# A change to a kernel

A Trainium2 kernel in raw Bass. Each change is traced through the code before it is run; then its result is given, and at the end why.

## The inputs

From the reference program:

~~~python
D_MODEL = 1024
BATCH = 1
SEQ = 512
DEPTH = 2
P_DIM = 256
N_EVEN = (DEPTH + 1) // 2
N_ODD = DEPTH // 2
EPS = 1e-6
A_HEADS = 8
A_HEAD_DIM = 128
A_WIDTH = A_HEADS * A_HEAD_DIM
A_CHUNK = 64
B_HEADS = 16
B_HEAD_DIM = 64
B_WIDTH = B_HEADS * B_HEAD_DIM
B_RANK_W = 64
B_RANK_A = 64
B_LN_EPS = 64e-5
RW_SLAB = 3 * B_WIDTH + B_RANK_W + B_RANK_A
EV_WIDTH = A_WIDTH + B_WIDTH
EV_IN = 3 * A_WIDTH + RW_SLAB + EV_WIDTH
C_HEADS = 8
C_HEAD_DIM = 64
C_WIDTH = C_HEADS * C_HEAD_DIM
C_BLOCK = 256
C_TOPK = 3
C_QCHUNK = 16
D_BLOCKS = 8
D_BLOCK_DIM = 128
D_WIDTH = D_BLOCKS * D_BLOCK_DIM
D_CONV = 4
LRU_C = 8.0
OD_WIDTH = C_WIDTH + D_WIDTH
OD_IN = 3 * C_WIDTH + D_WIDTH + OD_WIDTH
kernel_name = 'hybrid_hgrn2_rwkv7_moba_rglru_trunk'
~~~

The reference program's inputs, by name, type and shape:

~~~text
x: float32 [1, 512, 1024]
p: float32 [2, 1, 512, 256]
ev_norm: float32 [1, 1024]
ev_w_in: float32 [1, 1024, 8320]
ev_w_out: float32 [1, 2048, 1024]
hg_lb_logits: float32 [1, 1024]
hg_norm: float32 [1, 1024]
rw_mu: float32 [1, 3200]
rw_w0: float32 [1, 1024]
rw_w2: float32 [1, 64, 1024]
rw_a0: float32 [1, 1024]
rw_a2: float32 [1, 64, 1024]
rw_k_k: float32 [1, 1024]
rw_k_a: float32 [1, 1024]
rw_r_k: float32 [1, 1024]
rw_ln_g: float32 [1, 1024]
rw_ln_b: float32 [1, 1024]
od_norm: float32 [1, 1024]
od_w_in: float32 [1, 1024, 4096]
od_w_out: float32 [1, 1536, 1024]
lru_conv_w: float32 [1, 4, 1024]
lru_conv_b: float32 [1, 1024]
lru_wa: float32 [1, 8, 128, 128]
lru_ba: float32 [1, 1024]
lru_wx: float32 [1, 8, 128, 128]
lru_bx: float32 [1, 1024]
lru_lambda: float32 [1, 1024]
ple_proj: float32 [2, 256, 1024]
ple_gate: float32 [2, 1024, 1024]
ple_norm: float32 [2, 1024]
final_norm: float32 [1024]
~~~

## The kernel

This version passes the check below. Parts that the changes do not touch are left out, as marked.

~~~python
from contextlib import ExitStack
import numpy as np
import concourse.bass as bass
from concourse import mybir
F32 = mybir.dt.float32
F32R = mybir.dt.float32r
U8 = mybir.dt.uint8
ALU = mybir.AluOpType
ACT = mybir.ActivationFunctionType
T = 512
D = 1024
P = 128
KC = D // P
CH = 4
L = T // CH
# ... lines 16 to 22 left out
OD_ROUNDS = 4
TILES = 8
# ... lines 25 to 31 left out
U_ODD = U_PRJ1 + 4
U_OUT1 = U_ODD + 2 * TILES * OD_ROUNDS
U_GAT1 = U_OUT1 + 3 * KC
N_UNITS = U_GAT1 + 2 * KC
ODD_OUTPUTS = (0, 1, 2, 4, 5, 6, 7, 8, 9, 3, 10, 11)
SLOTS = 4
# ... lines 38 to 40 left out
CW0, CW1, CW2, CW3, CONV_B, BA, BX, LAM, CNEG, CPOS = range(10)
N_OD, N_ODP = 8, 10
PER_ROUND = dict(
    w_hi=1, w_ready=1, units_done=1,
    x_added=8, sq_ready=8, sq_summed=7, sq_used=1, ln_done=1, rstd=1, hn_ready=8, hi_ready=8, h_ready=8,
    p_hi=2, p_ready=2, prj_evac=4, gate_z=8, gate_sig=8, gate_mul=8, y_hi=1, y_split=1,
# ... lines 47 to 49 left out
    hg_state=3, hg_o=1, hg_sq=1, hg_ssq=1, hg_ln=1, hg_rstd=1, hg_n=1, hg_y=1,
    rw_wx=1, rw_ax=1, rw_sw=1, rw_av=1, rw_ksq=1, rw_ssq=1, rw_prep=3, rw_rk=1, rw_m1=1, rw_ln=1, rw_rn=1,
    rw_bon=1, rw_bonus=1, rw_exp=2, rw_kk=2, rw_ops=4, rw_tr=4, rw_tok=4, rw_reset=1,
    rw_qk=3, rw_masked=5, rw_pt=10, rw_pa=10, rw_pb=10, rw_n=10, rw_x=12,
    rw_g=1, rw_ge=1, rw_uw=2, rw_ua=1, rw_ub=1, rw_mr=1, rw_nu=1, rw_np=1, rw_mt=1, rw_rp=1, rw_c=6, rw_z=6, rw_s=6, rw_yc=1,
    rw_dsq=1, rw_var=1, rw_lnv=1, rw_rstd=1, rw_norm=2, rw_y=1,
    ofree0=4, ofree1=4, cur_o=1, o_sig=3, o_gate=3, mo_vt=1, mo_vtok=1, mo_s=8, mo_mask=8, mo_max=8, mo_neg=8, mo_exp=8, mo_inv=8, mo_p=8,
    mo_tr=8, mo_pt=8, mo_pv=4, mo_y=1,
    conv_pad=1, ru_conv=8, cneg_set=1, ru_r_mm=2, ru_i_mm=2, ru_r=2, ru_i=2, ru_th=2, ru_clamp=2, ru_a=2, ru_u1=2, ru_u2=2, ru_d=2, ru_e=2,
    ru_ix=2, ru_b=2, ru_h=2, ru_y=2,
)
def count(name, r, j=0):
    value = r * PER_ROUND[name] + j + 1
    assert not isinstance(value, int) or value > 0, (name, r, j)
    return value
def tile_unit(i, j):
    if isinstance(i, int) and i == 0:
        return 2 * {3: 0, 0: 1, 1: 2, 2: 3}.get(j, j)
    if isinstance(i, int) and i == EV_ROUNDS:
        return EV_UNITS - 2
    return i * 2 * TILES + 2 * j
def bank_turn(i, j):
    if j % 2 and isinstance(i, int) and i == 0:
        return {3: 0, 1: 1, 5: 2, 7: 3}[j]
    if j % 2 and isinstance(i, int) and i == EV_ROUNDS:
        return 0
    return j // 2
def freed(i, j):
    return count(f"free{j % 2}", i, bank_turn(i, j))
def trunk(nc, xT, pT, wall, par_e, par_o, gains, w2a2, lru_w, masks, out):
    ctx = ExitStack()
    with ctx:
        def sb(name, shape, dt=F32):
            return ctx.enter_context(nc.sbuf_tensor(name, shape, dt))
        sem = {n: ctx.enter_context(nc.semaphore(n)) for n in PER_ROUND}
        raw_loaded = [ctx.enter_context(nc.semaphore(f"raw_loaded{i}")) for i in range(SLOTS)]
        x_loaded = [ctx.enter_context(nc.semaphore(f"x_loaded{i}")) for i in range(4)]
        masks_loaded = ctx.enter_context(nc.semaphore("masks_loaded"))
        x_again = ctx.enter_context(nc.semaphore("x_again"))
        const_loaded = ctx.enter_context(nc.semaphore("const_loaded"))
        w2_loaded = ctx.enter_context(nc.semaphore("w2_loaded"))
# ... lines 91 to 95 left out
        w_raw = sb("w_raw", [P, SLOTS, 4 * P])
        w_hi = sb("w_hi", [P, SLOTS, 4, P], F32R)
        w_lo = sb("w_lo", [P, SLOTS, 4, P], F32R)
        h_split = sb("h_split", [P, 2 * KC, T], F32R)
# ... lines 100 to 111 left out
        bank = [psum[:, n, :] for n in range(8)]
# ... lines 113 to 172 left out
        og = place(3 * T).rearrange("p (r t) -> p r t", r=3)
        osig = place(3 * T).rearrange("p (r t) -> p r t", r=3)
        xd = place(2 * (T + 8)).rearrange("p (r t) -> p r t", r=2)
        xc = place(2 * T).rearrange("p (r t) -> p r t", r=2)
        u_r, u_i, u_th, u_1, u_2 = ((place(T), place(T)) for _ in range(5))
        lru_slot = place(4 * P).rearrange("p (k t) -> p k t", k=4)
        cneg = place(2)
        cur_o = place(2 * N_ODP).rearrange("p (k b) -> p k b", b=2)
# ... lines 181 to 204 left out
        def _(sp):
# ... lines 206 to 212 left out
            def load_unit(g, slot):
                sp.dma_start(w_raw[:, slot, :], wall[bass.ds(g * SLOTS + slot, 1), :, :]).then_inc(raw_loaded[slot], 16)
            for slot in range(SLOTS):
                load_unit(0, slot)
            sp.dma_start(masks_in, masks[0]).then_inc(masks_loaded, 16)
            with sp.Fori(1, N_UNITS // SLOTS) as g:
                for slot in range(SLOTS):
                    sp.wait_ge(sem["w_ready"], count("w_ready", g * SLOTS + slot - SLOTS))
                    load_unit(g, slot)
            for slot in range(N_UNITS % SLOTS):
                g = N_UNITS // SLOTS
                sp.wait_ge(sem["w_ready"], count("w_ready", (g - 1) * SLOTS + slot))
                load_unit(g, slot)
            for c in range(KC):
                sp.wait_ge(sem["hn_ready"], count("hn_ready", 4, c))
# ... lines 228 to 230 left out
        def _(pool):
            def split_unit(g, slot, first=False):
                u = g * SLOTS + slot
                pool.wait_ge(raw_loaded[slot], 16 * (g + 1))
                if not first:
                    pool.wait_ge(sem["units_done"], count("units_done", u - SLOTS))
# ... lines 237 to 239 left out
                pool.tensor_tensor(w_lo[:, slot, :, :], w_raw[:, slot, :],
                                          w_hi[:, slot, :, :].bitcast(F32).rearrange("p k n -> p (k n)"), ALU.subtract).then_inc(sem["w_ready"], 1)
            for slot in range(SLOTS):
                split_unit(0, slot, first=True)
            with pool.Fori(1, N_UNITS // SLOTS) as g:
                for slot in range(SLOTS):
                    split_unit(g, slot)
            for slot in range(N_UNITS % SLOTS):
                split_unit(N_UNITS // SLOTS, slot)
        @block.tensor
        def _(pe):
            def mm(o, lhsT, rhs, start=True, stop=True):
                return pe.matmul(o, lhsT, rhs, start=start, stop=stop, skip_group_check=True)
            def split_products(o, slot, j, hi, lo, start, stop):
                mm(o, w_hi[:, slot, j, :], hi, start, False)
                mm(o, w_hi[:, slot, j, :], lo, False, False)
                return mm(o, w_lo[:, slot, j, :], hi, False, stop)
            def half_tile(r, j, half, unit0, free, first_free, stage=None):
                o = bank[j % 2][:, :]
                if half == 0 and not first_free:
                    pe.wait_ge(sem[f"{free}{j % 2}"], count(f"{free}{j % 2}", r, j // 2 - 1))
                slot = (unit0 + 2 * j + half) % SLOTS
                pe.wait_ge(sem["w_ready"], r * 2 * TILES + unit0 + 2 * j + half + 1)
                for k in range(4):
                    c = 4 * half + k
                    if stage is not None:
                        pe.wait_ge(sem["h_ready"], count("h_ready", stage, c))
                    last = split_products(o, slot, k, h_split[:, c, :], h_split[:, KC + c, :], c == 0, c == KC - 1)
                last.then_inc(sem["units_done"], 1)
            def tile(r, j, unit0, free, first_free, stage=None):
                half_tile(r, j, 0, unit0, free, first_free, stage)
                half_tile(r, j, 1, unit0, free, first_free, stage)
            def part_tile(i, j, first, end, stage=None):
                o = bank[j % 2][:, :]
                turn = bank_turn(i, j)
                if first == 0:
                    if turn:
                        pe.wait_ge(sem[f"free{j % 2}"], count(f"free{j % 2}", i, turn - 1))
                    elif not (isinstance(i, int) and i == 0):
                        pe.wait_ge(sem[f"free{j % 2}"], count(f"free{j % 2}", i - 1, 3))
                for c in range(first, end):
                    u = tile_unit(i, j) + c // 4
                    slot = (u if isinstance(i, int) else 2 * j + c // 4) % SLOTS
                    if c % 4 == 0 or c == first:
                        pe.wait_ge(sem["w_ready"], u + 1)
                    if stage is not None:
                        pe.wait_ge(sem["h_ready"], count("h_ready", stage, c))
                    last = split_products(o, slot, c % 4, h_split[:, c, :], h_split[:, KC + c, :], c == 0, c == KC - 1)
                    if c % 4 == 3:
                        last.then_inc(sem["units_done"], 1)
# ... lines 290 to 294 left out
            def embed(layer, m, unit0, banks):
                pe.wait_ge(sem["p_ready"], count("p_ready", layer, 1))
                pe.wait_ge(sem["w_ready"], count("w_ready", unit0 + m))
                for n in range(2):
                    for c in range(2):
                        last = split_products(bank[banks[n]], (unit0 + m) % SLOTS, 2 * n + c, h_split[:, p_slot[layer] + c, :],
                                              h_split[:, KC + p_slot[layer] + c, :], c == 0, c == 1)
                last.then_inc(sem["units_done"], 1)
            def is_first(r):
                return isinstance(r, int) and r == 0
            def low_rank(r):
                pe.wait_ge(w2_loaded, (r + 1) * 32)
                if is_first(r):
# ... lines 308 to 329 left out
            def token_rows(r, n, head):
# ... lines 331 to 336 left out
                elif n == 1:
# ... lines 338 to 344 left out
                for p in range(4):
# ... lines 346 to 348 left out
                    elif n == 3:
# ... lines 350 to 359 left out
            def products(r):
                pe.wait_ge(sem["rw_ops"], count("rw_ops", r, 2))
                if not is_first(r):
# ... lines 363 to 366 left out
            def key_products(r, half):
                if half == 0:
                    pe.wait_ge(sem["rw_masked"], count("rw_masked", r, 2))
                    pe.wait_ge(sem["rw_ops"], count("rw_ops", r, 3))
                for p in (2 * half, 2 * half + 1):
                    last = scores(r, k_t, p)
                if half:
                    last.then_inc(sem["rw_qk"], 1)
            def turned_products(r):
                pe.wait_ge(sem["rw_bonus"], count("rw_bonus", r))
                if not is_first(r):
# ... lines 378 to 475 left out
            def hg_values(r):
                pe.wait_ge(sem["free0"], freed(r, 4))
                pe.wait_ge(sem["hg_masked"], count("hg_masked", r, 0))
                for c in range(CH):
                    last = pe.transpose(H0[:, c * L:(c + 1) * L], hv[:, c * L:(c + 1) * L], ident)
                last.then_inc(sem["hg_vt"], 1)
            def hg_level(r, lvl):
# ... lines 483 to 488 left out
                elif lvl > 2:
                    pe.wait_ge(sem["hg_masked"], count("hg_masked", r, lvl - 2))
                keys = hk if lvl == 0 else kr[:, lvl % 4, :]
                for c in range(CH):
# ... lines 493 to 499 left out
            def hg_diagonal(r):
                pe.wait_ge(sem["hg_masked"], count("hg_masked", r, 5))
                for c in range(CH):
# ... lines 503 to 506 left out
            def hg_keys(r):
# ... lines 508 to 510 left out
                for c in range(CH - 1):
                    last = pe.transpose(H0[:, c * L:(c + 1) * L], kr[:, 3, c * L:(c + 1) * L], ident)
                last.then_inc(sem["hg_kt"], 1)
            def hg_changes(r):
                pe.wait_ge(sem["hg_ktok"], count("hg_ktok", r))
                for c in range(CH - 1):
                    last = mm(H0[:, c * L:(c + 1) * L], h_ktok[:, c * L:(c + 1) * L], h_vtok[:, c * L:(c + 1) * L])
                last.then_inc(sem["hg_kv"], 1)
            def hg_outputs(r):
                pe.wait_ge(sem["hg_masked"], count("hg_masked", r, 7))
                for c in range(CH):
                    at = slice(c * L, (c + 1) * L)
                    mm(H1[:, at], h_vtok[:, at], attn[:, at], c == 0, c == 0)
                for c in range(1, CH):
# ... lines 525 to 531 left out
            def even_round(i, head=True, pair=True):
                r = i - 1
                first = is_first(i)
# ... lines 535 to 562 left out
                if pair and not is_first(r):
# ... lines 564 to 658 left out
            def out_projection(stage, unit0, n_chunks, y_from):
                ring = lambda c: (c - n_chunks) % 8
                for c in range(n_chunks - 4):
                    pe.wait_ge(sem["y_split"], count("y_split", 0, y_from + c))
                    for half in range(2):
                        if stage == 2 and c == 0 and half == 1:
                            pe.wait_ge(sem["mo_y"], count("mo_y", OD_ROUNDS - 1))
                        u = unit0 + 2 * c + half
                        pe.wait_ge(sem["w_ready"], count("w_ready", u))
                        for k in range(4):
                            last = split_products(bank[4 * half + k], u % SLOTS, k, h_split[:, ring(c), :],
                                                  h_split[:, KC + ring(c), :], c == 0, False)
                        last.then_inc(sem["units_done"], 1)
                for n in range(KC):
                    u = unit0 + 2 * (n_chunks - 4) + n
                    pe.wait_ge(sem["w_ready"], count("w_ready", u))
                    for k in range(4):
                        c = n_chunks - 4 + k
                        if n == 0:
                            pe.wait_ge(sem["y_split"], count("y_split", 0, y_from + c))
                        last = split_products(bank[n], u % SLOTS, k, h_split[:, ring(c), :], h_split[:, KC + ring(c), :],
                                              False, k == 3)
                    last.then_inc(sem["units_done"], 1)
            def gate_projection(stage, unit0):
                for c in range(4):
                    pe.wait_ge(sem["h_ready"], count("h_ready", stage, c))
                    for half in range(2):
                        u = unit0 + 2 * c + half
                        pe.wait_ge(sem["w_ready"], count("w_ready", u))
                        for k in range(4):
                            n = 4 * half + k
                            if c == 0 and n < 7:
                                pe.wait_ge(sem["x_added"], count("x_added", stage - 1, n + 1))
                            elif c == 0:
                                pe.wait_ge(sem["ln_done"], count("ln_done", stage))
                            last = split_products(bank[(n + 1) % 8], u % SLOTS, k, h_split[:, c, :], h_split[:, KC + c, :],
                                                  c == 0, False)
                        last.then_inc(sem["units_done"], 1)
                        if c == 0 and half == 0:
                            sumsq(stage, bank[0])
                for n in range(KC):
                    u = unit0 + 8 + n
                    pe.wait_ge(sem["w_ready"], count("w_ready", u))
                    for k in range(4):
                        if n == 0:
                            pe.wait_ge(sem["h_ready"], count("h_ready", stage, 4 + k))
                        last = split_products(bank[(n + 1) % 8], u % SLOTS, k, h_split[:, 4 + k, :], h_split[:, KC + 4 + k, :],
                                              False, k == 3)
                    last.then_inc(sem["units_done"], 1)
# ... lines 708 to 710 left out
            out_projection(0, U_OUT0, 2 * KC, 0)
# ... lines 712 to 721 left out
            def mo_values(r):
                pe.wait_ge(sem["ofree1"], count("ofree1", r, 1))
                if not (isinstance(r, int) and r == 0):
                    pe.wait_ge(sem["mo_pt"], count("mo_pt", r - 1, 7))
                for c in range(CH):
                    last = pe.transpose(bank[4][:, c * L:(c + 1) * L], mv[:, c * L:(c + 1) * L], ident)
                last.then_inc(sem["mo_vt"], 1)
            def mo_scores(r, qt):
# ... lines 730 to 732 left out
                elif not (isinstance(r, int) and r == 0):
                    pe.wait_ge(sem["ru_i"], count("ru_i", r - 1, 1))
                pe.wait_ge(sem["ofree1"], count("ofree1", r, 0))
                pe.wait_ge(sem["ofree0"], count("ofree0", r, 1))
# ... lines 737 to 743 left out
            def mo_transposes(r, n):
                qt = n // 2
                pe.wait_ge(sem["mo_p"], count("mo_p", r, n))
                if n:
                    pe.wait_ge(sem["mo_pt"], count("mo_pt", r, n - 1))
# ... lines 749 to 753 left out
            def mo_output(r, qt):
                pe.wait_ge(sem["mo_pt"], count("mo_pt", r, 2 * qt + 1))
                if qt == 0 and not (isinstance(r, int) and r == 0):
                    pe.wait_ge(sem["mo_y"], count("mo_y", r - 1))
# ... lines 758 to 762 left out
                last.then_inc(sem["mo_pv"], 1)
            def ru_gates(r, b):
                pe.wait_ge(sem["ru_conv"], count("ru_conv", r, 4 * b + 3))
                if b == 0:
                    pe.wait_ge(lru_loaded, (r + 1) * 16)
                    if not (isinstance(r, int) and r == 0):
                        pe.wait_ge(sem["ru_i"], count("ru_i", r - 1, 0))
# ... lines 770 to 774 left out
            def odd_round(i):
                first = isinstance(i, int) and i == 0
                for j in range(4):
                    tile(i, j, U_ODD, "ofree", first and j < 2, 2 if first and j == 0 else None)
                ru_gates(i, 0)
                mo_scores(i, 0)
                mo_values(i)
                for qt in range(CH):
                    half_tile(i, 4 + qt, 0, U_ODD, "ofree", False)
                    if qt:
                        mo_output(i, qt - 1)
                    if qt + 1 < CH:
                        mo_scores(i, qt + 1)
                    mo_transposes(i, 2 * qt)
                    half_tile(i, 4 + qt, 1, U_ODD, "ofree", False)
                    mo_transposes(i, 2 * qt + 1)
                ru_gates(i, 1)
                mo_output(i, CH - 1)
# ... lines 793 to 802 stand in the diff
        def _(act):
            def f(o, i, func, bias=0.0, scale=1.0, **kw):
                return act.activation(o, i, func, bias=bias, scale=scale, **kw)
            def tile_done(r, j, unit0=None):
                act.wait_ge(sem["units_done"], (tile_unit(r, j) if unit0 is None else r * 2 * TILES + unit0 + 2 * j) + 2)
            def is_first(r):
                return isinstance(r, int) and r == 0
            def squares(stage, c):
                if stage:
                    act.wait_ge(sem["x_added"], count("x_added", stage - 1, c))
                    if c == 0:
                        act.wait_ge(sem["sq_used"], count("sq_used", stage - 1))
                if c >= 3:
                    act.wait_ge(sem["sq_summed"], count("sq_summed", stage, c - 3))
                f(sq[:, c % 2, :] if c else sq_sum, x[:, c, :], ACT.Square).then_inc(sem["sq_ready"], 1)
            def root(stage, o):
                act.preload_act_table_set("natural_log_exp_and_others")
                act.wait_ge(sem["sq_used"], count("sq_used", stage))
# ... lines 821 to 823 left out
            def high_half(stage, c):
                act.wait_ge(sem["hn_ready"], count("hn_ready", stage, c))
                f(h_split[:, c, :], hn[:, c % 2, :], ACT.Copy).then_inc(sem["hi_ready"], 1)
            def split_embedding(layer, units_before):
                act.wait_ge(p_loaded, 16 * (layer + 1))
                act.wait_ge(sem["units_done"], units_before)
                for c in range(2):
                    f(h_split[:, p_slot[layer] + c, :], p_raw[:, c, :], ACT.Copy).then_inc(sem["p_hi"], 1)
            def embedding_tiles(layer, m, unit0, banks):
                act.wait_ge(sem["units_done"], unit0 + m + 1)
                for n in range(2):
                    last = f(prj[:, 2 * m + n, :], bank[banks[n]], ACT.Copy)
                last.then_inc(sem["prj_evac"], 1)
            def output_high(unit0, n_chunks, y_from, rows, c):
                if c == 0:
                    act.wait_ge(sem["units_done"], EV_UNITS if unit0 == U_OUT0 else unit0)
                elif c == 6:
                    act.wait_ge(sem["units_done"], unit0)
                if c >= 8:
                    act.wait_ge(sem["units_done"], unit0 + 2 * (c - 7))
                f(h_split[:, (c - n_chunks) % 8, :], y[:, rows[c], :], ACT.Copy).then_inc(sem["y_hi"], 1)
# ... lines 845 to 860 left out
            def level_copies(r, lvl):
# ... lines 862 to 867 left out
                elif lvl == 3 and not is_first(r):
                    act.wait_ge(sem["hg_kt"], count("hg_kt", r - 1))
                keys = hk if lvl == 1 else kr[:, (lvl - 1) % 4, :]
                f(halves(qp[:, lvl % 4, :], m)[0], halves(qp[:, (lvl - 1) % 4, :], m)[0], ACT.Copy).then_inc(sem["hg_even"], 1)
                f(halves(kr[:, lvl % 4, :], m)[1], halves(keys, m)[1], ACT.Copy).then_inc(sem["hg_even"], 1)
            def shifted(i, n, j):
                tile_done(i, j)
                if n == 0:
                    act.wait_ge(sem["cur_e"], count("cur_e", i))
                    if is_first(i):
# ... lines 878 to 880 left out
                else:
                    act.wait_ge(sem[f"free{(j - 1) % 2}"], freed(i, j - 1))
                f(shift[:, 1:T + 1], bank[j % 2][:, :], ACT.Copy, scale=cur_e[:, MU_K + n:MU_K + n + 1]).then_inc(sem["shifted"], 1)
            def token_rows(r, n):
                act.wait_ge(sem["rw_tr"], count("rw_tr", r, n))
                if n == 3:
                    f(ga.rearrange("p g r e s t -> p (g r e) s t")[:, :, 1, :], bank[0].rearrange("p (c t) -> p c t", t=64),
                      ACT.Copy).then_inc(sem["rw_tok"], 1)
                    return
                dst = (v_tok, rw_m[:, :, :, 2, :], rw_m[:, :, :, 3, :])[n]
                f(dst, bank[1 if n == 0 else 0].rearrange("p (c e t) -> p e c t", e=2, c=4), ACT.Copy).then_inc(sem["rw_tok"], 1)
            def inverse_pt(r, lvl, grp):
                act.wait_ge(sem["rw_pt"], count("rw_pt", r, 2 * (lvl - 1) + grp))
                dst, src = inverse_views(lvl, grp, 0)
                f(dst, src, ACT.Copy).then_inc(sem["rw_pa"], 1)
            def value_rows(r):
                act.wait_ge(sem["rw_g"], count("rw_g", r))
                f(ga.rearrange("p g r e s t -> p g (r e) s t")[:, :, :, 0, :],
                  psum[:, 2:4, 0:256].rearrange("p g (n t) -> p g n t", t=64), ACT.Copy).then_inc(sem["rw_ge"], 1)
            def solved_rows(r):
                act.wait_ge(sem["rw_uw"], count("rw_uw", r, 0))
                f(uw_at[:, 0:T].rearrange("p (q n) -> p q n", q=2), psum[:, 4:6, 0:256], ACT.Copy).then_inc(sem["rw_ua"], 1)
            def transitions(r):
                act.wait_ge(sem["rw_mr"], count("rw_mr", r))
                for e in range(2):
                    last = f(by_parity(m_t[rows[e], :, rows[e]]),
                             psum[rows[e], 6:8, :].rearrange("p g (c s t) -> p g c s t", c=4, s=2)[:, :, :, 1, :], ACT.Copy)
# ... lines 908 to 917 left out
            def even_round(i, head=True, pair=True):
                r = i - 1
                high = lambda c: output_high(U_OUT0, 2 * KC, 0, range(2 * KC), c)
# ... lines 921 to 923 left out
                if is_first(i):
                    tile_done(0, 3)
                    act.wait_ge(sem["zeroed"], count("zeroed", 0))
                    f(shift[:, 1:T + 1], bank[1][:, :], ACT.Copy, scale=mu_lr[:, 0:1]).then_inc(sem["lr_shift"], 1)
                    act.wait_ge(sem["free1"], freed(0, 3))
                    f(lr[0:64, :], lr[0:64, :], ACT.Tanh).then_inc(sem["lr_ready"], 1)
                if pair:
                    act.wait_ge(sem["cur_r"], count("cur_r", r))
                    act.wait_ge(sem["rw_wx"], count("rw_wx", r))
                    f(e_neg[:, :, 1:RL + 1], R0[:, :].rearrange("p (c t) -> p c t", c=RC), ACT.Sigmoid, bias=cur_r[:, W0:W0 + 1]).then_inc(sem["rw_sw"], 1)
                    act.wait_ge(sem["rw_ax"], count("rw_ax", r))
                    f(w_a, R1[:, :], ACT.Sigmoid, bias=cur_r[:, A0:A0 + 1]).then_inc(sem["rw_av"], 1)
# ... lines 936 to 951 left out
                    if not is_first(r):
                        out_scale(r - 1)
                if not head:
                    tile_done(i, 3)
                    act.wait_ge(sem["free1"], freed(i - 1, 3))
                    f(sig_a, bank[1][:, :], ACT.Sigmoid).then_inc(sem["sig_gb"], 1)
# ... lines 958 to 960 left out
                if head:
                    tile_done(i, 0)
                    f(sig_b, bank[0][:, :], ACT.Sigmoid).then_inc(sem["sig_q"], 1)
                if pair:
                    if is_first(r):
                        act.wait_ge(sem["zeroed"], count("zeroed", 0))
                    f(xinv.rearrange("p r (n t) -> p (r n) t", t=64), ident64.unsqueeze(1).to_broadcast([P, RC, RL]),
                      ACT.Copy).then_inc(sem["rw_reset"], 1)
                if head:
                    tile_done(i, 1)
                    if pair and not is_first(r):
                        act.wait_ge(sem["free1"], freed(i - 1, 3))
                    f(sig_a, bank[1][:, :], ACT.Sigmoid).then_inc(sem["sig_f"], 1)
                    act.wait_ge(sem["free0"], freed(i, 0))
                    f(sig_b, bank[1][:, :], ACT.Sigmoid, scale=-1.0).then_inc(sem["free1"], 1)
                    tile_done(i, 2)
                    act.wait_ge(sem["fk"], count("fk", i, 0))
                    f(sig_a, bank[0][:, :], ACT.Sigmoid).then_inc(sem["sig_ga"], 1)
                if pair:
                    token_rows(r, 0)
                    token_rows(r, 1)
                    for lvl in range(1, 6):
# ... lines 983 to 986 left out
                        elif lvl == 4:
                            value_rows(r)
                    if head:
                        tile_done(i, 3)
                        act.wait_ge(sem["free0"], freed(i, 2))
                        f(sig_a, bank[1][:, :], ACT.Sigmoid).then_inc(sem["sig_gb"], 1)
# ... lines 993 to 1001 left out
                if head:
# ... lines 1003 to 1007 left out
                    f(hv, bank[0][:, :], ACT.Copy).then_inc(sem["free0"], 1)
                    level_copies(i, 4)
                    act.wait_ge(sem["hg_vt"], count("hg_vt", i))
                    f(h_vtok, H0[:, :], ACT.Copy).then_inc(sem["hg_vtok"], 1)
# ... lines 1012 to 1021 left out
                if head:
# ... lines 1023 to 1028 left out
                    f(h_ktok[:, 0:3 * L], H0[:, 0:3 * L], ACT.Copy).then_inc(sem["hg_ktok"], 1)
# ... lines 1030 to 1039 left out
            def output_sums(stage, unit_end):
# ... lines 1041 to 1045 left out
                act.wait_ge(sem["units_done"], unit_end)
                for c in range(4, KC):
                    high_half(stage + 1, c)
            def gates(stage, between=None):
                for n in range(KC):
# ... lines 1051 to 1053 left out
                    f(sg[:, n % 2, :], sg[:, n % 2, :], ACT.Sigmoid).then_inc(sem["gate_sig"], 1)
# ... lines 1055 to 1061 left out
            for c in range(6, 2 * KC):
                if c == 2 * KC - 1:
                    act.wait_ge(sem["rw_y"], count("rw_y", EV_ROUNDS - 1))
                output_high(U_OUT0, 2 * KC, 0, range(2 * KC), c)
# ... lines 1066 to 1072 left out
            act.wait_ge(sem["units_done"], U_ODD)
# ... lines 1074 to 1085 left out
            def transposed(i, n):
                w = (n // 2 + 1) * L
                act.wait_ge(sem["mo_tr"], count("mo_tr", i, n))
                if n >= 2:
                    act.wait_ge(sem["mo_pv"], count("mo_pv", i, n // 2 - 1))
                f(prob_t[:, n % 2, 0:w], bank[4][:, 0:w], ACT.Copy).then_inc(sem["mo_pt"], 1)
            def lru_input(i, b):
                if not is_first(i):
                    act.wait_ge(sem["ru_conv"], count("ru_conv", i - 1, 4 * b + 3))
                f(xd[:, b, 3:T + 3], bank[0][:, :], ACT.Copy).then_inc(sem["ofree0"], 1)
            def lru_scales(r):
                act.wait_ge(sem["cneg_set"], count("cneg_set", r))
                for b in range(2):
                    act.wait_ge(sem["ru_th"], count("ru_th", r, b))
                    f(u_r[b], u_r[b], ACT.Exp, scale=cneg[:, b:b + 1]).then_inc(sem["ru_a"], 1)
                    f(u_1[b], u_th[b], ACT.Ln, bias=bias[:, 3:4]).then_inc(sem["ru_u1"], 1)
                    act.wait_ge(sem["ru_clamp"], count("ru_clamp", r, b))
                    f(u_2[b], u_2[b], ACT.Ln).then_inc(sem["ru_u2"], 1)
            def lru_roots(r):
# ... lines 1105 to 1110 stand in the diff
                if not is_first(i):
                    act.wait_ge(sem["ru_i_mm"], count("ru_i_mm", i - 1, 1))
                act.dma_start(lru_slot, lru_w[i] if isinstance(i, int) else lru_w[bass.ds(i, 1), :, :, :]).then_inc(lru_loaded, 16)
                tile_done(i, 0, U_ODD)
                lru_input(i, 0)
                tile_done(i, 1, U_ODD)
                act.wait_ge(sem["conv_pad"], count("conv_pad", 0))
                f(mq, bank[1][:, :], ACT.Copy).then_inc(sem["ofree1"], 1)
                if not is_first(i):
                    lru_scales(i - 1)
                    lru_roots(i - 1)
                tile_done(i, 3, U_ODD)
                f(mv, bank[1][:, :], ACT.Copy).then_inc(sem["ofree1"], 1)
                weights(i, 0)
                weights(i, 1)
# ... lines 1126 to 1131 stand in the diff
                    if n == 0:
                        tile_done(i, 4, U_ODD)
                        lru_input(i, 1)
                for b in range(2):
                    at = 6 if b == 0 else 2
                    act.wait_ge(sem["ru_r_mm"], count("ru_r_mm", i, b))
# ... lines 1138 to 1164 stand in the diff
        def _(dve):
            def is_first(r):
                return isinstance(r, int) and r == 0
            def tile_done(r, j, unit0=0):
                dve.wait_ge(sem["units_done"], r * 2 * TILES + unit0 + 2 * j + 2)
            def stt(o, a, scalar, b, op0, op1):
                return dve.scalar_tensor_tensor(out=o, in0=a, scalar=scalar, in1=b, op0=op0, op1=op1)
            def low_half(stage, c):
                dve.wait_ge(sem["hi_ready"], count("hi_ready", stage, c))
                dve.tensor_tensor(h_split[:, KC + c, :], hn[:, c % 2, :], h_split[:, c, :].bitcast(F32), ALU.subtract).then_inc(sem["h_ready"], 1)
            def normed(stage, g, dst):
                dve.wait_ge(sem["rstd"], count("rstd", stage))
                for c in range(KC):
                    if dst is hn and c >= 2:
                        dve.wait_ge(sem["h_ready"], count("h_ready", stage, c - 2))
                    o = hn[:, c % 2, :] if dst is hn else dst[:, c, :]
                    stt(o, x[:, c, :], gain[:, g, c:c + 1], rstd_s, ALU.mult, ALU.mult).then_inc(sem["hn_ready"], 1)
# ... lines 1182 to 1190 left out
            def split_embedding(layer):
                for c in range(2):
                    dve.wait_ge(sem["p_hi"], count("p_hi", layer, c))
                    dve.tensor_tensor(h_split[:, KC + p_slot[layer] + c, :], p_raw[:, c, :], h_split[:, p_slot[layer] + c, :].bitcast(F32),
                                      ALU.subtract).then_inc(sem["p_ready"], 1)
            def output_low(n_chunks, y_from, rows, c):
                ring = (c - n_chunks) % 8
                dve.wait_ge(sem["y_hi"], count("y_hi", 0, y_from + c))
                dve.tensor_tensor(h_split[:, KC + ring, :], y[:, rows[c], :], h_split[:, ring, :].bitcast(F32),
                                  ALU.subtract).then_inc(sem["y_split"], 1)
# ... lines 1201 to 1223 left out
            dve.tensor_tensor(par_t[:, 0, :], ev[:, LB_LOGIT, :], ev[:, LB_LOGIT, :], ALU.subtract).then_inc(sem["par_dve"], 1)
# ... lines 1225 to 1229 left out
            dve.tensor_tensor(par_t[:, 0, :], par_t[:, 0, :], par_t[:, 0, :], ALU.subtract).then_inc(sem["par_dve"], 1)
# ... lines 1231 to 1242 left out
            dve.tensor_scalar(od[:, CNEG, :], par_t[:, 0, :], -8.0, None, ALU.mult).then_inc(sem["par_dve"], 1)
# ... lines 1244 to 1252 left out
            def gated(i, j, ready, sig, dst):
                dve.wait_ge(sem[ready], count(ready, i - 1 if j == 3 else i))
                if j == 3 and not is_first(i - 1):
                    dve.wait_ge(sem["rw_y"], count("rw_y", i - 2))
                dve.tensor_tensor(dst, bank[j % 2][:, :], sig, ALU.mult).then_inc(sem[f"free{j % 2}"], 1)
            def mixed(i, n, j, dst):
                dve.wait_ge(sem["shifted"], count("shifted", i, n))
                stt(dst, bank[j % 2][:, :], cur_e[:, OMU_K + n:OMU_K + n + 1], shift[:, 0:T], ALU.mult, ALU.add).then_inc(sem[f"free{j % 2}"], 1)
            def level(r, lvl, parts=(0, 1)):
                if lvl == 0:
                    dve.wait_ge(sem["fk"], count("fk", r, 1))
                    if not is_first(r):
# ... lines 1265 to 1285 left out
            def masked(r, lvl):
# ... lines 1287 to 1291 left out
                elif lvl < LEVELS:
# ... lines 1293 to 1299 left out
            def states(r):
                dve.wait_ge(sem["hg_kv"], count("hg_kv", r))
                dve.tensor_copy(h_state[:, 0:P], H0[:, 0:P]).then_inc(sem["hg_state"], 1)
                for c in range(1, CH - 1):
# ... lines 1304 to 1312 left out
            def decay_sums(r):
# ... lines 1314 to 1318 left out
                dve.tensor_scalar(t2, w_a, 1.0, cur_r[:, K_A:K_A + 1], ALU.subtract, ALU.mult).then_inc(sem["rw_prep"], 1)
# ... lines 1320 to 1408 left out
            def even_round(i, head=True, pair=True):
                r = i - 1
                low = lambda c: output_low(2 * KC, 0, range(2 * KC), c)
                if pair:
                    if not is_first(r):
# ... lines 1414 to 1423 left out
                if is_first(i):
# ... lines 1425 to 1430 left out
                if is_first(i):
# ... lines 1432 to 1437 left out
                if pair:
                    head_out(r)
                    if not is_first(r):
# ... lines 1441 to 1530 left out
                dve.tensor_scalar(hn[:, c % 2, :], x[:, c, :], gain[:, stage, c:c + 1], None, ALU.mult).then_inc(sem["hn_ready"], 1)
            def add_outputs(stage, first_tile):
                for n in range(KC):
                    dve.wait_ge(sem["units_done"], first_tile + n + 1)
# ... lines 1535 to 1546 left out
            def gates(stage, first_tile):
# ... lines 1548 to 1553 left out
                for n in range(KC):
                    if stage == 1 and n == 2:
                        split_embedding(1)
                    dve.wait_ge(sem["units_done"], first_tile + n + 1)
# ... lines 1558 to 1567 left out
            for c in range(4, 2 * KC):
                output_low(2 * KC, 0, range(2 * KC), c)
# ... lines 1570 to 1589 left out
            def convolve(i, b, k):
                if k == 0:
                    dve.wait_ge(sem["conv_pad"], count("conv_pad", 0))
                    dve.wait_ge(sem["ofree0"], count("ofree0", i, 2 * b))
                    if not is_first(i):
                        dve.wait_ge(sem["ru_ix"], count("ru_ix", i - 1, b))
                    dve.tensor_scalar(xc[:, b, :], xd[:, b, 0:T], cur_o[:, CW0, b:b + 1], cur_o[:, CONV_B, b:b + 1], ALU.mult,
                                      ALU.add).then_inc(sem["ru_conv"], 1)
                else:
                    dve.wait_ge(sem["ru_conv"], count("ru_conv", i, 4 * b + k - 1))
                    stt(xc[:, b, :], xd[:, b, k:k + T], cur_o[:, CW0 + k, b:b + 1], xc[:, b, :], ALU.mult, ALU.add).then_inc(sem["ru_conv"], 1)
            def gate_tile(i, n, j):
                tile_done(i, j, U_ODD)
                dve.tensor_copy(og[:, n, :], bank[j % 2][:, :]).then_inc(sem[f"ofree{j % 2}"], 1)
            def gate(i, n):
                dve.wait_ge(sem["o_sig"], count("o_sig", i, n))
                dve.tensor_tensor(og[:, n, :], og[:, n, :], osig[:, n, :], ALU.mult).then_inc(sem["o_gate"], 1)
            def row(base, r, step=1):
                return y[:, base + r * step, :] if isinstance(r, int) else y[:, bass.ds(r * step + base, 1), :].rearrange("p a t -> p (a t)")
            def lru_differences(r):
# ... lines 1610 to 1615 stand in the diff
                    dve.tensor_tensor(u_2[b], u_2[b], u_i[b], ALU.mult).then_inc(sem["ru_b"], 1)
# ... lines 1617 to 1625 stand in the diff
                dve.tensor_copy(cur_o, od[:, :, bass.ds(i * 2, 2)]).then_inc(sem["cur_o"], 1)
                dve.wait_ge(sem["cur_o"], count("cur_o", i))
                for k in range(4):
                    convolve(i, 0, k)
                if not is_first(i):
                    lru_differences(i - 1)
                tile_done(i, 2, U_ODD)
# ... lines 1633 to 1641 stand in the diff
                    normalise(i, n)
# ... lines 1643 to 1655 stand in the diff
                for b in range(2):
# ... lines 1657 to 1679 stand in the diff
def kernel(**inputs):
    import concourse.bacc as bacc
    from concourse.bass_utils import run_bass_kernel_spmd as run
    a = {n: np.asarray(v) for n, v in inputs.items()}
    def units(w):
        k, n = w.shape
        return w.reshape(k // P, P, n // P, P).transpose(0, 2, 1, 3)
    def pack(blocks):
        b = np.stack(blocks)
        return b.reshape(-1, 4, P, P).transpose(0, 2, 1, 3).reshape(-1, P, 4 * P)
    def column_tiles(w, tiles):
        u = units(w)
        return pack([u[k, n] for n in tiles for k in range(KC)])
    w_in = a["ev_w_in"][0]
    za, zr, gates = 0, 24, 49
    order = [zr + 24]
    for i in range(EV_ROUNDS + 1):
# ... lines 1697 to 1703 left out
    for i in range(OD_ROUNDS):
# ... lines 1705 to 1713 left out
    wall = np.concatenate([
        column_tiles(w_in, order), by_output(a["ple_proj"][0]), rows(a["ev_w_out"][0]), rows(a["ple_gate"][0]),
        by_output(a["ple_proj"][1]),
        column_tiles(a["od_w_in"][0], od_order), rows(a["od_w_out"][0], ODD_OUTPUTS),
# ... lines 1718 to 1735 left out
    lru_w = np.stack([a["lru_wa"][0], a["lru_wx"][0]], axis=1).reshape(OD_ROUNDS, 4, P, P).transpose(0, 2, 1, 3)
    t = np.arange(P)
    m8 = np.zeros((P, N_MASK), np.float32)
    for lvl in range(LEVELS):
# ... lines 1740 to 1744 left out
        if lvl < 6:
            early, late = (h[h < 64] for h in (even, odd))
            row = t[:, None] % 64
            pairs = (row // (2 * m) == early[None] // (2 * m)) & (row % (2 * m) >= m)
            m8[:, 2432 + lvl * P:2432 + (lvl + 1) * P] = np.tile(pairs, (1, 4))
            if lvl == 5:
                pairs = (row // (2 * m) == late[None] // (2 * m)) & (row % (2 * m) < m)
# ... lines 1752 to 1754 left out
    row, col = t[:, None] % 64, t[None, 0:64]
    m8[:, 3328:3456] = np.concatenate([row < col, row <= col], axis=1)
# ... lines 1757 to 1775 left out
~~~

## The check

Each version is built for the chip and then run in the instruction-level simulator with its race detector on. The run must end, and the outputs must be finite and agree with the reference within bounds. A version can fail by a data race, a semaphore race, a deadlock, NaN or inf, wrong values, a read of memory that it has not written, or a refusal by the build. The simulator fills memory that was never written with NaN and refuses most reads of bytes that still belong to an earlier tile.

## Change 1, to the kernel above

~~~diff
--- before.py
+++ after.py
@@ -793,10 +793,36 @@
             odd_round(0)
             with pe.Fori(1, OD_ROUNDS) as i:
                 odd_round(i)
-            pe.wait_ge(sem["ofree0"], count("ofree0", OD_ROUNDS - 1, 3))
-            pe.wait_ge(sem["ofree1"], count("ofree1", OD_ROUNDS - 1, 3))
-            pe.wait_ge(sem["ru_i"], count("ru_i", OD_ROUNDS - 1, 1))
-            out_projection(2, U_OUT1, 4 + KC, 2 * KC)
+            def odd_out_projection():
+                r = OD_ROUNDS - 1
+                last_reader = {0: ("ofree0", 3), 1: ("ofree1", 3), 4: ("mo_pt", 7), 6: ("ru_i", 0), 2: ("ru_i", 1), 5: ("mo_y", 0)}
+                pe.wait_ge(sem["y_split"], count("y_split", 0, 2 * KC))
+                for half in range(2):
+                    pe.wait_ge(sem["w_ready"], count("w_ready", U_OUT1 + half))
+                for n in (0, 1, 4, 6, 7, 2, 3, 5):
+                    if n in last_reader:
+                        name, j = last_reader[n]
+                        pe.wait_ge(sem[name], count(name, r, j))
+                    last = split_products(bank[n], (U_OUT1 + n // 4) % SLOTS, n % 4, h_split[:, 0, :], h_split[:, KC, :], True, False)
+                    if n in (3, 5):
+                        last.then_inc(sem["units_done"], 1)
+                for c in range(1, KC):
+                    pe.wait_ge(sem["y_split"], count("y_split", 0, 2 * KC + c))
+                    for half in range(2):
+                        u = U_OUT1 + 2 * c + half
+                        pe.wait_ge(sem["w_ready"], count("w_ready", u))
+                        for k in range(4):
+                            last = split_products(bank[4 * half + k], u % SLOTS, k, h_split[:, c, :], h_split[:, KC + c, :], False, False)
+                        last.then_inc(sem["units_done"], 1)
+                for n in range(KC):
+                    u = U_OUT1 + 2 * KC + n
+                    pe.wait_ge(sem["w_ready"], count("w_ready", u))
+                    for k in range(4):
+                        if n == 0:
+                            pe.wait_ge(sem["y_split"], count("y_split", 0, 3 * KC + k))
+                        last = split_products(bank[n], u % SLOTS, k, h_split[:, k, :], h_split[:, KC + k, :], False, k == 3)
+                    last.then_inc(sem["units_done"], 1)
+            odd_out_projection()
             gate_projection(3, U_GAT1)
             sumsq(4, bank[1])
         @block.scalar
@@ -1105,6 +1131,14 @@
                 for b in range(2):
                     act.wait_ge(sem["ru_d"], count("ru_d", r, b))
                     f(u_2[b], u_2[b], ACT.Exp, bias=bias[:, 4:5], scale=0.5).then_inc(sem["ru_e"], 1)
+            def odd_output_high(c):
+                if c == 0:
+                    act.wait_ge(sem["units_done"], U_OUT1 - 1)
+                elif c == 4:
+                    act.wait_ge(sem["units_done"], U_OUT1)
+                elif c >= KC:
+                    act.wait_ge(sem["units_done"], U_OUT1 + 2 * (c - KC + 1))
+                f(h_split[:, c % KC, :], y[:, ODD_OUTPUTS[c], :], ACT.Copy).then_inc(sem["y_hi"], 1)
             def odd_round(i, last=False):
                 act.preload_act_table_set("natural_log_exp_and_others")
                 act.wait_ge(sem["cur_o"], count("cur_o", i))
@@ -1126,6 +1160,9 @@
                 act.wait_ge(sem["mo_vt"], count("mo_vt", i))
                 f(m_vtok, bank[4][:, :], ACT.Copy).then_inc(sem["mo_vtok"], 1)
                 for n in range(2 * CH):
+                    if last and n == 2 * CH - 1:
+                        odd_output_high(0)
+                        odd_output_high(1)
                     transposed(i, n)
                     if n + 2 < 2 * CH:
                         weights(i, n + 2)
@@ -1138,27 +1175,32 @@
                     f(u_r[b], bank[at][:, :], ACT.Sigmoid, bias=cur_o[:, BA, b:b + 1]).then_inc(sem["ru_r"], 1)
                     act.wait_ge(sem["ru_i_mm"], count("ru_i_mm", i, b))
                     f(u_i[b], bank[at + 1][:, :], ACT.Sigmoid, bias=cur_o[:, BX, b:b + 1]).then_inc(sem["ru_i"], 1)
+                def gate_sigmoid(n):
+                    name, j = (("ofree1", 2), ("ofree0", 3), ("ofree1", 3))[n]
+                    act.wait_ge(sem[name], count(name, i, j))
+                    f(osig[:, n, :], og[:, n, :], ACT.Sigmoid).then_inc(sem["o_sig"], 1)
                 if last:
-                    output_high(U_OUT1, 4 + KC, 2 * KC, ODD_OUTPUTS, 0)
+                    gate_sigmoid(0)
+                    odd_output_high(2)
+                    odd_output_high(3)
                 for b in range(2):
                     act.wait_ge(sem["ru_r"], count("ru_r", i, b))
                     f(u_th[b], u_r[b], ACT.Tanh, scale=cur_o[:, CPOS, b:b + 1]).then_inc(sem["ru_th"], 1)
-                for n, free in ((0, ("ofree1", 2)), (1, ("ofree0", 3)), (2, ("ofree1", 3))):
-                    act.wait_ge(sem[free[0]], count(free[0], i, free[1]))
-                    f(osig[:, n, :], og[:, n, :], ACT.Sigmoid).then_inc(sem["o_sig"], 1)
+                if not last:
+                    gate_sigmoid(0)
+                gate_sigmoid(1)
+                gate_sigmoid(2)
             odd_round(0)
             with act.Fori(1, OD_ROUNDS - 1) as i:
                 odd_round(i)
             odd_round(OD_ROUNDS - 1, last=True)
-            for c in range(1, 3):
-                output_high(U_OUT1, 4 + KC, 2 * KC, ODD_OUTPUTS, c)
             act.preload_act_table_set("natural_log_exp_and_others")
             lru_scales(OD_ROUNDS - 1)
             lru_roots(OD_ROUNDS - 1)
-            for c in range(3, 4 + KC):
+            for c in range(4, 4 + KC):
                 if c == 9:
                     act.wait_ge(sem["ru_y"], count("ru_y", OD_ROUNDS - 1, 1))
-                output_high(U_OUT1, 4 + KC, 2 * KC, ODD_OUTPUTS, c)
+                odd_output_high(c)
             output_sums(2, U_GAT1)
             gates(3)
         @block.vector
@@ -1610,6 +1652,10 @@
                 for b in range(2):
                     dve.wait_ge(sem["ru_u2"], count("ru_u2", r, b))
                     dve.tensor_tensor(u_2[b], u_2[b], u_1[b], ALU.subtract).then_inc(sem["ru_d"], 1)
+            def lru_output(r, b):
+                dve.wait_ge(sem["ru_h"], count("ru_h", r, b))
+                dve.wait_ge(sem["o_gate"], count("o_gate", r, 1 + b))
+                dve.tensor_tensor(row(4 + b, r, 2), u_th[b], og[:, 1 + b, :], ALU.mult).then_inc(sem["ru_y"], 1)
             def lru_states(r):
                 for b in range(2):
                     dve.wait_ge(sem["ru_e"], count("ru_e", r, b))
@@ -1617,9 +1663,17 @@
                     dve.wait_ge(sem["ru_b"], count("ru_b", r, b))
                     dve.tensor_tensor_scan(out=u_th[b], data0=u_r[b], data1=u_2[b], initial=0.0, op0=ALU.mult,
                                            op1=ALU.add).then_inc(sem["ru_h"], 1)
-                    dve.wait_ge(sem["ru_h"], count("ru_h", r, b))
-                    dve.wait_ge(sem["o_gate"], count("o_gate", r, 1 + b))
-                    dve.tensor_tensor(row(4 + b, r, 2), u_th[b], og[:, 1 + b, :], ALU.mult).then_inc(sem["ru_y"], 1)
+                    if b == 0:
+                        lru_output(r, 0)
+            def odd_output_low(c):
+                dve.wait_ge(sem["y_hi"], count("y_hi", 0, 2 * KC + c))
+                dve.tensor_tensor(h_split[:, KC + c % KC, :], y[:, ODD_OUTPUTS[c], :], h_split[:, c % KC, :].bitcast(F32),
+                                  ALU.subtract).then_inc(sem["y_split"], 1)
+            def attention_output(i):
+                gate(i, 0)
+                dve.wait_ge(sem["mo_pv"], count("mo_pv", i, 3))
+                dve.wait_ge(sem["o_gate"], count("o_gate", i, 0))
+                dve.tensor_tensor(row(0, i), bank[5][:, :], og[:, 0, :], ALU.mult).then_inc(sem["mo_y"], 1)
             def odd_round(i, last=False):
                 if not is_first(i):
                     dve.wait_ge(sem["ru_th"], count("ru_th", i - 1, 1))
@@ -1633,9 +1687,6 @@
                 dve.tensor_copy(mk, bank[0][:, :]).then_inc(sem["ofree0"], 1)
                 if not is_first(i):
                     lru_states(i - 1)
-                    dve.wait_ge(sem["ru_a"], count("ru_a", i - 1, 1))
-                    dve.wait_ge(sem["ru_y"], count("ru_y", i - 1, 1))
-                dve.tensor_copy(cneg, cur_o[:, CNEG, :]).then_inc(sem["cneg_set"], 1)
                 attend(i, 0)
                 attend(i, 1)
                 for n in range(2 * CH):
@@ -1643,13 +1694,24 @@
                     if n % 2 and n + 1 < 2 * CH:
                         attend(i, n + 1)
                         attend(i, n + 2)
+                    if n == 1:
+                        if not is_first(i):
+                            lru_output(i - 1, 1)
+                            dve.wait_ge(sem["ru_a"], count("ru_a", i - 1, 1))
+                            dve.wait_ge(sem["ru_y"], count("ru_y", i - 1, 1))
+                        dve.tensor_copy(cneg, cur_o[:, CNEG, :]).then_inc(sem["cneg_set"], 1)
                     if 2 <= n < 6:
                         convolve(i, 1, n - 2)
                     if n == 3:
                         gate_tile(i, 0, 5)
                     if n == 5:
                         gate_tile(i, 1, 6)
+                if last:
+                    odd_output_low(0)
+                    odd_output_low(1)
                 gate_tile(i, 2, 7)
+                if last:
+                    attention_output(i)
                 for b in range(2):
                     dve.wait_ge(sem["ru_i"], count("ru_i", i, b))
                     dve.tensor_tensor(u_i[b], u_i[b], xc[:, b, :], ALU.mult).then_inc(sem["ru_ix"], 1)
@@ -1657,23 +1719,21 @@
                     dve.wait_ge(sem["ru_th"], count("ru_th", i, b))
                     dve.tensor_scalar(u_2[b], u_th[b], float(2.0 ** -103), float(2.0 ** 41), ALU.max, ALU.mult).then_inc(sem["ru_clamp"], 1)
                 if last:
-                    output_low(4 + KC, 2 * KC, ODD_OUTPUTS, 0)
-                gate(i, 0)
-                dve.wait_ge(sem["mo_pv"], count("mo_pv", i, 3))
-                dve.wait_ge(sem["o_gate"], count("o_gate", i, 0))
-                dve.tensor_tensor(row(0, i), bank[5][:, :], og[:, 0, :], ALU.mult).then_inc(sem["mo_y"], 1)
+                    odd_output_low(2)
+                    odd_output_low(3)
+                else:
+                    attention_output(i)
                 gate(i, 1)
                 gate(i, 2)
             odd_round(0)
             with dve.Fori(1, OD_ROUNDS - 1) as i:
                 odd_round(i)
             odd_round(OD_ROUNDS - 1, last=True)
-            for c in range(1, 3):
-                output_low(4 + KC, 2 * KC, ODD_OUTPUTS, c)
             lru_differences(OD_ROUNDS - 1)
             lru_states(OD_ROUNDS - 1)
-            for c in range(3, 4 + KC):
-                output_low(4 + KC, 2 * KC, ODD_OUTPUTS, c)
+            lru_output(OD_ROUNDS - 1, 1)
+            for c in range(4, 4 + KC):
+                odd_output_low(c)
             add_outputs(2, U_GAT1 - KC)
             gates(3, U_GAT1 + 8)
             normed(4, 4, prj)
~~~

### Trace

1. Hunks in order.
 - PE: `out_projection(2, U_OUT1, 4 + KC, 2 * KC)` becomes `odd_out_projection`. It touches banks 0–7, `h_split` slots, `y_split`, `w_ready` and `units_done`, and replaces three upfront waits by per-bank waits.
 - ACT: new `odd_output_high`, slot `c % KC`. Chunks 0 and 1 move before `transposed(i, 7)`, chunks 2 and 3 after `gate_sigmoid(0)`, and chunks 4–11 stay at the tail.
 - DVE: `lru_output` is split out, with b=1 and the `cneg` copy moved to n==1. New `odd_output_low` and `attention_output` are added, the latter earlier in the last round.

2. Bank reuse on PE. The order is `(0, 1, 4, 6, 7, 2, 3, 5)`. Bank 0 waits `ofree0` index 3 (tile 6), and bank 1 waits `ofree1` index 3 (tile 7). Bank 4 waits `mo_pt` 7, the last `transposed`. Banks 6 and 7 are ACT's `at` and `at + 1` for b=0, and `ru_i` 0 follows both reads. Banks 2 and 3 are covered by `ru_i` 1. Bank 5 waits `mo_y`, the product that reads `bank[5]`. All eight have a guard.

3. Do the increments in that mixed order name the right units? Unit U_OUT1 holds n=0..3 and the next unit holds 4..7. The increment at n==3 comes after 0, 1 and 2, so unit 0 is finished. The increment at n==5 is last, so unit 1 is finished. Both `w_ready` counts are awaited beforehand. Later units are `U_OUT1 + 2 * c + half` for c=1..7 and U_OUT1+16+n; with the first two, 24 in all, equal to `3 * KC`.

4. Overwriting `h_split` at the start. Slots 0–3 are last read by half 0 of tile 7, unit U_OUT1-2, so `units_done >= U_OUT1 - 1` covers chunks 0–3. Slots 4–7 are read by half 1, and c==4 waits U_OUT1. For c=8, slot 0 waits U_OUT1+2, which is both halves of chunk 0. For c=11 the value is U_OUT1+8, chunk 3. The low half follows `y_hi`. These close.

5. Could the early chunks deadlock? ACT at n==7 waits for half 0 of tile 7. PE issues that before `mo_transposes(i, 6)`, and its `ofree1` index 2 comes from `gate_tile(i, 0, 5)` at DVE n==3. ACT then runs `transposed(7)`. DVE's `odd_output_low(0)` waits only for `y_hi`. `attention_output` waits for `o_sig` 0, which follows the two `ru_i` sigmoids, and these need PE `ru_gates(i, 1)`, fed by `convolve` at n=2..5. PE reaches `mo_output(i, 3)` without needing DVE's attention product. At the tail, DVE does `lru_output(3, 1)` before chunk 4, while ACT waits for `ru_y` only at c==9. No cycle appears.

6. Rows of `y`. Chunks 0, 1, 2 read rows 0, 1, 2, the attention rows of earlier rounds; `cur_o` of the last round follows them on DVE. Chunk 3 reads row 4 (round 0, b=0). Chunk 8 reads row 9, written by `lru_output(2, 1)` at n==1 of the last round, before `cneg_set`, which `lru_scales(3)` awaits. Rows 3, 10 and 11 stand behind `ru_y` at c==9. Each row has a writer ahead of it.

7. The moved `cneg` copy and `lru_output(i-1, 1)`. The copy waits for `ru_a(i-1, 1)`, ACT's last use of the old value. The consumer `lru_scales(i)` waits for `cneg_set` in the next round. `u_th[1]` is rewritten by ACT's Tanh only after `mo_tr` of later n, which depend on DVE's `normalise` after n==1. `og[:, 2, :]` is rewritten later by DVE itself, after its own wait for `ru_y(i-1, 1)` at n==1. Closed.

8. What comes after the projection? The old ring was `(c - n_chunks) % 8`. With 12 chunks, the last four, c=8..11, lay in slots 4–7. For stage 0 with 16 chunks, c=12..15 also lie in 4–7. The new `c % KC` puts c=8..11 in slots 0–3. The final PE loop reads `h_split[:, k, :]` and `h_split[:, KC + k, :]`, k=0..3, for every n=0..7, so slots 0–3 remain live until unit U_GAT1-1 ends.

9. Does the next writer of slots 0–3 wait for U_GAT1? It is `high_half(3, c)`, writing `h_split[:, c, :]`. In `output_sums` the printed lines are `act.wait_ge(sem["units_done"], unit_end)` and then `for c in range(4, KC): high_half(stage + 1, c)`. The wait stands directly before chunks 4–7, so chunks 0–3 are converted before it; `hn[:, c % 2, :]` is a two-slot ring taken in order. The function is unchanged, and its split matches the old layout, where only slots 4–7 were live at the end. `high_half` itself waits only for `hn_ready(3, c)`.

10. Could `hn_ready(3, 0)` imply that all eight output tiles are done? `add_outputs` waits `units_done >= first_tile + n + 1` per n, and the scaled copy into `hn` has no `rstd`, so it can follow as soon as x chunk 0 is added. The exact interleave is in left-out lines. If DVE added all eight first, or ACT took all squares first, the order would be implied and the printed wait for `unit_end` before chunks 4–7 would be redundant. Its position, directly before chunks 4–7, makes it likely that chunks 0–3 run early.

11. Run by hand: tile n=0 ends with `units_done` = U_GAT1-7. DVE adds x chunk 0 and scales `hn` slot 0. ACT writes `h_split[:, 0, :]` while PE reads that slot for n=1..7, and `low_half` then writes slot KC+0 likewise. Nothing printed orders these writes after PE's reads. PE's `gate_projection` waits for `h_ready` only as a reader.

12. Weighing: the banks, units, rows and waits inside the projection hold. The relocation of the last four chunks into slots 0–3 collides with the early conversion in unchanged `output_sums`. The forecast is a race on `h_split` between ACT (then DVE) and PE, which the detector reports before any value comparison. The remaining doubt is the left-out order inside `output_sums` and `add_outputs`.

Verdict before the run: it fails with a data race (chance of passing: 21 in 100).

### Result

The version failed with a data race.

~~~text
RaceCondition: Single-core race (core 0)
WRITE(h_split) without proper synchronization with prior op READ(h_split) which is PE instruction #7640, but this WRITE is only synchronized with PE instructions through #7615.
Prior Instruction I-8782 :  PE Matmult wait:S[w_ready]>=270 out=[dt.float32@psum_set+1536:[[4096, 128], [1, 512]]] in=[dt.float32r@h_split_set:[[8192, 128], [1, 512]], dt.float32r@w_hi_set+512:[[2048, 128], [1, 128]]] start_tensor_calc=False stop_tensor_calc=False tile_size=(128, 128) tile_position=(0, 0) 
Current Instruction I-10176 : ACT Activation wait:S[hn_ready]>=25 out=[dt.float32r@h_split_set:[[8192, 128], [1, 512]]] in=[dt.float32@mix_set+5120:[[28800, 128], [1, 512]], 0, 1, 0] func=ActivationFunctionType.Copy  update:S[hi_ready]++1
~~~

## Trying a fix

Steps 8 to 11 found this. `hn_ready` >= 25 is `high_half(3, 0)` on ACT, writing `h_split` slot 0. PE #7640 reads that slot for bank 3, whose unit needs `w_ready` 270; DVE's wait covers PE only through #7615. Chunks 8 to 11 need slots 4 to 7.

~~~diff
--- before.py
+++ after.py
@@ -821,5 +821,5 @@
                         if n == 0:
                             pe.wait_ge(sem["y_split"], count("y_split", 0, 3 * KC + k))
-                        last = split_products(bank[n], u % SLOTS, k, h_split[:, k, :], h_split[:, KC + k, :], False, k == 3)
+                        last = split_products(bank[n], u % SLOTS, k, h_split[:, 4 + k, :], h_split[:, KC + 4 + k, :], False, k == 3)
                     last.then_inc(sem["units_done"], 1)
             odd_out_projection()
@@ -1138,6 +1138,7 @@
                     act.wait_ge(sem["units_done"], U_OUT1)
                 elif c >= KC:
-                    act.wait_ge(sem["units_done"], U_OUT1 + 2 * (c - KC + 1))
-                f(h_split[:, c % KC, :], y[:, ODD_OUTPUTS[c], :], ACT.Copy).then_inc(sem["y_hi"], 1)
+                    act.wait_ge(sem["units_done"], U_OUT1 + 2 * (c - 3))
+                slot = c if c < KC else c - 4
+                f(h_split[:, slot, :], y[:, ODD_OUTPUTS[c], :], ACT.Copy).then_inc(sem["y_hi"], 1)
             def odd_round(i, last=False):
                 act.preload_act_table_set("natural_log_exp_and_others")
@@ -1668,5 +1669,6 @@
             def odd_output_low(c):
                 dve.wait_ge(sem["y_hi"], count("y_hi", 0, 2 * KC + c))
-                dve.tensor_tensor(h_split[:, KC + c % KC, :], y[:, ODD_OUTPUTS[c], :], h_split[:, c % KC, :].bitcast(F32),
+                slot = c if c < KC else c - 4
+                dve.tensor_tensor(h_split[:, KC + slot, :], y[:, ODD_OUTPUTS[c], :], h_split[:, slot, :].bitcast(F32),
                                   ALU.subtract).then_inc(sem["y_split"], 1)
             def attention_output(i):
~~~

Slots 0 to 3 are last read before the final eight units, so `hn_ready` now covers their overwrite; slots 4 to 7 keep the `unit_end` wait. Chunk 8 reuses chunk 4's slot and waits for `U_OUT1 + 10`, and chunk 11 for `U_OUT1 + 16`. PE reaches those counts without chunks 8 to 11, so no cycle forms. The early chunks keep their places. The remaining risk is a second fault in the left-out tail that the race hid. Chance of passing: 91 in 100.

The patched version passed the check.

The run confirms that the slot move cures the fault in the simulator; the patched version was not run on a chip. Its cost is look-ahead: chunks 8 to 11 wait for chunks 4 to 7, no longer for 0 to 3. "Chunks 8 to 11 need slots 4 to 7" is too strong: a wait for `U_GAT1` before `high_half(3, 0)` would also order the writes, though no run tried it.

## Why change 1 failed

The deciding rule comes from the message and the code: a slot that another engine reads may be overwritten only after a wait or a barrier that covers its last reader, and one finished output tile does not cover the other seven. Before the change `(c - n_chunks) % 8` kept the last four chunks in slots 4 to 7, behind `unit_end`. The output of a chip could be wrong too, since the Trainium skill's overview says engines synchronize only through semaphores: later tiles could multiply x scaled by its gain in place of `y`.

The trace in hindsight. The forecast was right. Steps 8 to 11 decided it, and the message confirms the pair for chunk 0.

Recounted: unit U_OUT1+16 is U_GAT1-8, so tile n=0 does end at `units_done` = U_GAT1-7, and the reported reader, n=3, lies inside the claimed n=1..7.

Steps 9 and 10 inferred from the position of the `unit_end` wait that chunks 0–3 run early, because the start of `output_sums` is left out; the run settles that doubt for chunk 0. Step 2 on the other users of the banks and step 7 on `normalise` also lean on left-out lines. The patched version keeps those lines and passes in the simulator. The `low_half` write in step 11 is not named by the message.

To carry over. When a change renumbers the slots of a shared buffer, check which slots stay live in its final loop against the next phase's unchanged writers, and whether the wait before each of those writes covers the new slots.
